# A change to a kernel

A Trainium2 kernel in raw Bass. Each change is traced through the code before it is run; then its result is given, and at the end why.

## The inputs

From the reference program:

~~~python
D_MODEL = 1024
BATCH = 1
SEQ = 256
DEPTH = 2
DEC_BATCH = 8
DEC_SEQ = 4
PAST_LEN = 2048
PAGE_SIZE = 128
N_BRANCH = 4
BRANCH_WIDTH = D_MODEL // N_BRANCH
EPS = 1e-6
GLA_HEADS = 4
GLA_HEAD_K = BRANCH_WIDTH // GLA_HEADS // 2
GLA_HEAD_V = BRANCH_WIDTH // GLA_HEADS
GLA_GATE_RANK = 16
GLA_GATE_TAU = 16.0
GLA_CHUNK = 32
MLA_HEADS = 4
MLA_NOPE_DIM = 64
MLA_ROPE_DIM = 32
MLA_V_DIM = BRANCH_WIDTH // MLA_HEADS
MLA_Q_LORA = 256
MLA_KV_LORA = 128
ROPE_THETA = 10000.0
Q_BLOCK = 128
RWKV_HEADS = 4
RWKV_HEAD = BRANCH_WIDTH // RWKV_HEADS
RWKV_DECAY_LORA = 64
RWKV_A_LORA = 64
RWKV_GATE_LORA = 128
RWKV_LN_EPS = 64e-5
MLSTM_HEADS = 4
MLSTM_HEAD_QK = BRANCH_WIDTH // MLSTM_HEADS
MLSTM_HEAD_V = BRANCH_WIDTH // MLSTM_HEADS
MLSTM_CHUNK = 64
MEM_LEN = 256
CA_HEADS = 4
CA_HEAD_DIM = D_MODEL // CA_HEADS
D_FF = 2816
CONV_W = 3
GLA_SIZES = (GLA_HEADS * GLA_HEAD_K, GLA_HEADS * GLA_HEAD_K, GLA_HEADS * GLA_HEAD_V, GLA_GATE_RANK, GLA_HEADS * GLA_HEAD_V)
~~~

The reference program's inputs, by name, type and shape:

~~~text
x_prompt: float32 [1, 256, 1024]
x_sample: float32 [8, 4, 1024]
mem_prompt: float32 [1, 256, 1024]
cache_ckv: float32 [2, 160, 128, 128]
cache_kpe: float32 [2, 160, 128, 32]
page_table: int32 [8, 16]
cache_mem_k: float32 [2, 8, 256, 4, 256]
cache_mem_v: float32 [2, 8, 256, 4, 256]
state_gla: float32 [2, 8, 4, 32, 64]
state_rwkv: float32 [2, 8, 4, 64, 64]
state_rwkv_shift: float32 [2, 8, 1024]
state_mlstm_c: float32 [2, 8, 4, 64, 64]
state_mlstm_n: float32 [2, 8, 4, 64]
state_mlstm_m: float32 [2, 8, 4]
state_conv: float32 [2, 8, 2, 2816]
norm_pre_mix: float32 [2, 1024]
norm_post_mix: float32 [2, 1024]
norm_pre_ca: float32 [2, 1024]
norm_post_ca: float32 [2, 1024]
norm_pre_ffn: float32 [2, 1024]
norm_post_ffn: float32 [2, 1024]
w_in: float32 [2, 1024, 7352]
gla_w_gate2: float32 [2, 16, 128]
gla_b_gate: float32 [2, 128]
gla_norm: float32 [2, 64]
mla_norm_q: float32 [2, 256]
mla_norm_kv: float32 [2, 128]
mla_w_uq: float32 [2, 256, 384]
mla_w_uk: float32 [2, 4, 128, 64]
mla_w_uv: float32 [2, 4, 128, 64]
rwkv_mu: float32 [2, 1024]
rwkv_w0: float32 [2, 256]
rwkv_w2: float32 [2, 64, 256]
rwkv_a0: float32 [2, 256]
rwkv_a2: float32 [2, 64, 256]
rwkv_g2: float32 [2, 128, 256]
rwkv_k_k: float32 [2, 256]
rwkv_k_a: float32 [2, 256]
rwkv_r_k: float32 [2, 4, 64]
rwkv_ln_w: float32 [2, 256]
rwkv_ln_b: float32 [2, 256]
mlstm_i_bias: float32 [2, 4]
mlstm_f_bias: float32 [2, 4]
mlstm_norm: float32 [2, 256]
w_branch: float32 [2, 4, 256, 1024]
w_out: float32 [2, 1024, 1024]
ca_norm_mem: float32 [2, 1024]
ca_w_q: float32 [2, 1024, 1024]
ca_w_k: float32 [2, 1024, 1024]
ca_w_v: float32 [2, 1024, 1024]
ca_w_o: float32 [2, 1024, 1024]
ffn_w_up: float32 [2, 1024, 5632]
ffn_conv_w: float32 [2, 3, 2816]
ffn_conv_b: float32 [2, 2816]
ffn_w_down: float32 [2, 2816, 1024]
~~~

## The kernel

This version passes the check below. Parts that the changes do not touch are left out, as marked.

~~~python
from contextlib import ExitStack
import numpy as np
import concourse.bass as bass
from concourse import mybir
F32 = mybir.dt.float32
I32 = mybir.dt.int32
ALU = mybir.AluOpType
ACT = mybir.ActivationFunctionType
AX = mybir.AxisListType
P = 128
D = 1024
KD = D // P
L = 2
TP, NB, TS = 256, 8, 4
# ... lines 15 to 76 left out
    tiles, at = [], 0
# ... lines 78 to 163 left out
for _n, _names in (
# ... lines 165 to 168 left out
        (4, "ca_max_s ca_p_s ca_pn_s ca_pt_s ca_pts ml_b ml_e ml_s ml_w mla_max_s mla_maxt mla_nm mla_ols mla_os mla_ot mla_p_s mla_pt_s "
# ... lines 170 to 187 left out
EACH.update({f"kv_full_pool{b}": 16 * POOL_PAGES[b] for b in range(NB)})
def program(nc, t_in, t_out):
    with ExitStack() as ctx:
# ... lines 191 to 199 left out
        def at(name, n=1):
            return S(name), n + PLACE.get(name, 0) + now[0] * EACH[SERIES.get(name, name)]
        def before(name, n=1):
# ... lines 203 to 220 left out
        ps = ctx.enter_context(nc.psum_tensor("banks", [P, 8, 512], F32))
# ... lines 222 to 435 left out
            def __init__(self, eng, chain):
                self.eng, self.chain, self.n = eng, chain, {}
            def __call__(self, ins, signal=None):
                name = SERIES.get(signal or self.chain, signal or self.chain)
                self.n[name] = self.n.get(name, 0) + 1
                own = self.n[name] - now[0] * EACH.get(name, 0)
                assert signal not in PLACE or 0 < own - PLACE[signal] <= TIMES[name], signal
                assert name == self.chain or 0 < own <= EACH[name], (name, own)
                ins.then_inc(S(name), 1)
                self.eng.wait_ge(S(name), self.n[name])
        dq = {}
        def dma(eng, name, dst, src):
            dq[name] = dq.get(name, 0) + 16
            eng.dma_start(dst, src).then_inc(S(name), 16)
        def dram(layer, name, group=t_in):
            return group[name][layer]
        def page_numbers(eng, b, parts):
            return [(p, eng.value_load(pages[0:1, b * PAGES + p:b * PAGES + p + 1], min_val=0, max_val=POOL - 1))
                    for p in range(PAGES) if p % 4 in parts]
        def cache(eng, layer, b, numbers, full="kv_full"):
            for p, page in numbers:
                src = t_in["pool"][layer, bass.ds(page, 1)].rearrange("g p a -> (g p) a")
                eng.dma_start(kv[b][p % 4][:, p // 4, :], src).then_inc(S(f"{full}{b}"), 16)
        with nc.Block() as block:
            @block.sync
            def _(sp):
                for k in range(KD):
                    sp.dma_start(X[:, k, :], t_in["x"][:, k, :]).then_inc(S(f"load_x{k}"), 16)
                sp.dma_start(pages[:, :], t_in["pages"]).then_inc(S("load_pages"), 16)
                for layer in range(L):
                    now[0] = layer
                    def slot(s):
                        if s >= RING:
                            sp.wait_ge(*at("gemm_done", slot_done(s - RING)))
                        elif layer:
                            sp.wait_ge(*before("gemm_done", slot_done(next(r for r in range(NSLOT - RING, NSLOT) if r % RING == s))))
                        sp.dma_start(ring[:, s % RING, :], t_in["w"][layer, s, :, :]).then_inc(S(f"slot_full{s % RING}"), 16)
                    for s in range(N_IN):
                        if s or layer:
                            slot(s)
                        if s == RING - 1:
                            if layer == 0:
                                sp.dma_start(con[:, NCON1:], t_in["const"][:, NCON1:]).then_inc(S("load_con"), 16)
                                sp.wait_ge(S("load_pages"), 16)
                            else:
                                sp.wait_ge(*before("gemm_done", len(TILES)))
                                sp.wait_ge(*before("stores_conv", 16))
                                sp.wait_ge(*before("post_ffn_done", KD))
                        for b, parts in {4: [(0, (0, 1, 2, 3))], 7: [(1, (0, 1, 2, 3))], 10: [(2, (3,))]}.get(s, []):
                            cache(sp, layer, b, page_numbers(sp, b, parts))
                    second, third = page_numbers(sp, 2, (0, 1, 2)), page_numbers(sp, 3, (3,))
                    sp.wait_ge(*at("gemm_done", slot_done(N_IN - 4)))
# ... lines 488 to 494 stand in the diff
                    cache(sp, layer, 5, half[1])
                    for s in range(N_IN, NSLOT):
                        if s in slot_after:
# ... lines 498 to 508 stand in the diff
                sp.wait_ge(S("store_y"), 16 * KD)
            @block.gpsimd
            def _(pool):
                dma(pool, "load_shift", r_hs[:, :, :], dram(0, "shift"))
                added = 0
                for layer in range(L):
                    now[0] = layer
                    def fold(norm):
                        nonlocal added
                        pool.wait_ge(*at(norm + "_sq", 1))
                        for k in range(1, KD):
                            pool.wait_ge(*at(norm + "_sq", k + 1))
                            ins = nc.gpsimd.tensor_tensor(SQ[:, 0, :], SQ[:, 0, :], SQ[:, k, :], ALU.add)
                            if k < KD - 1:
                                added += 1
                                ins.then_inc(S("square_added"), 1)
                                pool.wait_ge(S("square_added"), added)
                        ins.then_inc(S("rows_folded"), 1)
                    fold("pre_mix")
                    if layer == 0:
                        dma(pool, "load_mat", mat[:, :], dram(0, "mat"))
                        dma(pool, "load_gla", g_s0[:, :, :], dram(0, "gla"))
                        dma(pool, "load_m0", l_m0[0:4, :], dram(0, "ml_m"))
                    pool.wait_ge(*at("gla_state"))
                    if layer + 1 < L:
                        dma(pool, "load_shift", r_hs[:, :, :], dram(layer + 1, "shift"))
                    dma(pool, "stores", dram(layer, "gla_p", t_out), g_st[:, NCH, :])
                    dma(pool, "stores", dram(layer, "gla_s", t_out), g_s1[:, :, :])
                    pool.wait_ge(*at("mla_norm"))
                    dma(pool, "stores", dram(layer, "ckv", t_out), m_ck[:, :])
                    dma(pool, "stores", dram(layer, "kpe", t_out), m_kp[0:32, :])
                    if layer == 0:
# ... lines 541 to 558 stand in the diff
                    dma(pool, "load_ml", l_n0[:, :, :], dram(layer, "ml_n"))
                    pool.wait_ge(*at("ml_state"))
                    dma(pool, "stores_ml", dram(layer, "ml_c_s", t_out), l_c0[:, :, :])
                    dma(pool, "stores_ml", dram(layer, "ml_n_s", t_out), l_n0[:, :, :])
                    dma(pool, "stores_ml", dram(layer, "ml_c_p", t_out), l_cp[:, :, :])
                    dma(pool, "stores_ml", dram(layer, "ml_n_p", t_out), l_np[:, :])
                    dma(pool, "stores_ml", dram(layer, "ml_m_ps", t_out), l_mo[0:4, :])
                    pool.wait_ge(*at("stores_ml", 80))
                    pool.wait_ge(*at("ml_done"))
                    dma(pool, "load_rw", r_s0[:, :, :], dram(layer, "rwkv"))
                    pool.wait_ge(*at("rw_state"))
                    if layer + 1 < L:
                        dma(pool, "load_mat", mat[:, :], dram(layer + 1, "mat"))
                    dma(pool, "stores_rw", dram(layer, "rwkv_s", t_out), r_s0[:, :, :])
                    dma(pool, "stores_rw", dram(layer, "rwkv_p", t_out), r_st[:, :, :])
                    dma(pool, "stores_rw", dram(layer, "shift_ps", t_out), r_sh[:, :, :])
                    pool.wait_ge(*at("rw_done"))
                    pool.wait_ge(*at("stores_rw", 48))
                    dma(pool, "load_mem", c_mem[:, :, :], t_in["mem"])
                    for i in range(2 * NB):
                        if i == 6:
                            fold("pre_ca")
                            read_done(pool, "mem_v1")
                        elif i >= MEM_SLOTS:
                            j = i - MEM_SLOTS
                            pool.wait_ge(*at("ca_ss_s", j + 1) if j < NB else at("ca_o_s", j - NB + 1))
                        src = t_in["mem_k" if i < NB else "mem_v"][layer, i % NB]
                        dma(pool, f"ca_full{i % MEM_SLOTS}", c_kv[i % MEM_SLOTS][:, :], src)
                        if i == 6:
                            dma(pool, "stores_mem", dram(layer, "mem_kt", t_out), c_mkt[:, :, :])
                            dma(pool, "stores_mem", dram(layer, "mem_v", t_out), c_mv[:, :, :])
                    pool.wait_ge(*at("ca_oc_s"))
                    pool.wait_ge(*at("stores_mem", 32))
                    dma(pool, "load_conv", f_s[:, :, :], dram(layer, "conv"))
                    fold("pre_ffn")
                    if layer + 1 < L:
                        dma(pool, "load_gla", g_s0[:, :, :], dram(layer + 1, "gla"))
                        dma(pool, "load_m0", l_m0[0:4, :], dram(layer + 1, "ml_m"))
                    pool.wait_ge(*at("conv_state", KF))
                    dma(pool, "stores_conv", dram(layer, "conv_ps", t_out), f_o[:, :, :])
                    pool.wait_ge(*at("stores_conv", 16))
            @block.tensor
            def _(pe):
                for layer in range(L):
                    now[0] = layer
                    mm = nc.tensor.matmul
                    def add(out, lhs, rhs):
                        return mm(out, lhs, rhs, start=False, stop=True, skip_group_check=True)
                    def put(out, lhs, rhs):
                        return mm(out, lhs, rhs, start=True, stop=True, skip_group_check=True)
                    def turn(out, in_):
                        k = in_.shape[0]
                        return nc.tensor.transpose(out, in_, ident[0:k, 0:k])
# ... lines 612 to 658 left out
                    def mix(until):
                        for g, t, k in mixture[mixed[0]:until]:
                            d, n = t[1]
                            if k == 0:
                                bank_free(g)
                                if t[0] == "up" and d == 0 and n >= 2:
                                    pe.wait_ge(*at("ml_done" if n == 3 else "rw_done"))
                            slot_here(t[2] + k)
                            last = mm(ps[:, BANK[g], 0:N], block_of(t[2] + k), H[:, k, :] if t[0] == "gate" else O[:, 2 * n + k, :],
                                      start=k == 0, stop=k == t[3] - 1)
                            if k == t[3] - 1:
                                last.then_inc(S("gemm_done"), 1)
                        mixed[0] = until
# ... lines 672 to 799 left out
                            two = [(h, slice(32 * h, 32 * h + 32), ps[:, 2 * qt + h // 2, 256 * odd:256 * odd + nk])
                                   for h in (odd, 2 + odd)]
                            for h, r, out in two:
                                put(out, m_ql[:, h, q], m_ck[:, 0:nk])
                            for h, r, out in two:
                                last = add(out, m_qp[r, q], m_kp[r, 0:nk])
                        last.then_inc(S("mla_s"), 1)
                    fill(16)
                    for qt in range(2):
                        pe.wait_ge(*at("mla_pn", qt + 1))
                        for b in range(qt + 1):
                            for h in range(4):
                                last = turn(ps[:, 4 + b, h * P:(h + 1) * P], m_p[qt][:, h, b * P:(b + 1) * P])
                        last.then_inc(S("mla_pt"), 1)
                        fill(8)
                        pe.wait_ge(*at("mla_ptc", qt + 1))
                        for h in range(4):
                            for b in range(qt + 1):
                                last = mm(ps[:, qt, h * P:(h + 1) * P], m_cktok[:, b, :], m_pt[:, b, h, :],
                                          start=b == 0, stop=b == qt)
                        last.then_inc(S("mla_ol"), 1)
                        fill(4)
                    pe.wait_ge(*at("mla_qs"))
                    put(ps[:, 2, 0:P], ident, C("bias_own", P))
                    for b in range(NB):
                        g, f = b // 2, b % 2
                        add(ps[0:NS, 2, NS * g:NS * g + NS], m_qz[:, g, 32 * f:32 * f + 32], m_ck[:, TP:N])
                    for b in range(NB):
                        g, f = b // 2, b % 2
                        last = add(ps[0:NS, 2, NS * g:NS * g + NS], m_qpz[0:32, g, P * f:P * f + 32], m_kp[0:32, TP:N])
                    last.then_inc(S("mla_own"), 1)
                    def scores(b):
                        g, f = b // 2, b % 2
                        bank = S_BANK[g]
                        if b == 4:
                            pe.wait_ge(*at("mla_olc", 2))
                        pe.wait_ge(*at(f"kv_full{b}", 16 * (PAGES - POOL_PAGES[b])))
                        if POOL_PAGES[b]:
                            pe.wait_ge(*at(f"kv_full_pool{b}", 16 * POOL_PAGES[b]))
                        out = [ps[32 * j:32 * j + 32, bank, :].rearrange("p (i k) -> p i k", i=4) for j in range(4)]
                        for j in range(4):
                            mm(out[j], m_qz[:, g, 32 * f:32 * f + 32], turned(b, j), start=f == 0, stop=True, skip_group_check=True)
                        for k in range(0, P, 32):
                            for j in range(4):
                                last = add(out[j][:, :, k:k + 32], m_qpz[:, g, P * f + k:P * f + k + 32], rotary(b, j))
                        last.then_inc(S("page_scores"), 1)
                    def maxima(g):
                        if g == 1:
                            pe.wait_ge(*at("mla_olc", 2))
                        pe.wait_ge(*at("mla_top", g + 1))
                        turn(ps[0:1, TOP_BANK[g], 0:P], m_top[:, g:g + 1]).then_inc(S("mla_topt"), 1)
                    def maxima_back(g):
                        pe.wait_ge(*at("mla_max_s", g + 1))
# ... lines 853 to 858 stand in the diff
                    def values(g):
                        pe.wait_ge(*at("mla_pts", g + 1))
                        put(ps[:, 2, 384:385], C("sum_own", P), m_sums[:, 0:1])
                        add(ps[:, 2, 384:385], C("sum_own", P), m_sums[:, 1:2])
                        for b in (2 * g, 2 * g + 1):
                            c = P + P * (b % 2)
                            for i in range(4):
                                for j in range(4):
                                    r = slice(32 * j, 32 * j + 32)
                                    mm(ps[r, 2, c:c + P], m_pts[:, i, r], latents(b, j)[:, i, :],
                                       start=i == 0 and b % 2 == 0, stop=True, skip_group_check=True)
                            last = add(ps[0:NS, 2, c:c + P], m_pot[:, 0:NS], m_cktok[0:NS, 2, :])
                            last.then_inc(S("mla_pv"), 1)
                    def outputs(g):
                        pe.wait_ge(*at("mla_os", g + 1))
                        for f in range(2):
                            last = put(ps[:, 2, 16 * f:16 * f + 16], m_os[:, P * f:P * f + P], m_selr[:, 16 * f:16 * f + 16])
                        last.then_inc(S("mla_ot"), 1)
                    scores(0)
                    scores(1)
                    fill(4)
                    maxima(0)
                    scores(2)
                    maxima_back(0)
                    scores(3)
                    shares(0)
                    fill(4)
                    maxima(1)
                    values(0)
                    maxima_back(1)
                    fill(4)
                    outputs(0)
                    fill(2)
                    shares(1)
                    fill(4)
                    values(1)
                    fill(4)
                    outputs(1)
                    fill(6)
                    scores(4)
                    fill(4)
                    scores(5)
                    mix(3)
                    maxima(2)
                    mix(5)
                    maxima_back(2)
                    mix(6)
# ... lines 906 to 928 stand in the diff
                    for i, (c0, n) in enumerate(TT):
                        turn(ps[0:n, 0, i * 8:i * 8 + 4], l_g[0:4, c0:c0 + n])
                        turn(ps[0:n, 0, i * 8 + 4:i * 8 + 8], l_rows[0:4, L_WE + c0:L_WE + c0 + n])
                    for hp in range(2):
                        sel = C("sel_p", 2 * P, 4)[:, hp * P:(hp + 1) * P]
                        put(ps[:, 1 + hp, 0:N], sel, l_rows[0:4, L_EM:L_EM + N])
                        put(ps[:, 3, hp * NS:(hp + 1) * NS], sel, l_rows[0:4, L_WI:L_WI + NS])
                        put(ps[:, 3, 64 + hp * NB:64 + (hp + 1) * NB], sel, l_rows[0:4, L_SO:L_SO + NB])
                    for i, (c0, n) in enumerate(TT):
                        for hp in range(2):
                            c = i % 2 * 256 + hp * P
                            last = turn(ps[0:n, 4 + i // 2, c:c + P], PR[:, MK + hp, c0:c0 + n])
                    last.then_inc(S("ml_turned"), 1)
                    mix(20)
                    pe.wait_ge(*at("ml_k"))
                    for hp in range(2):
                        if hp:
                            pe.wait_ge(*at("ml_em"))
                        for h in (2 * hp, 2 * hp + 1):
                            bias = ps[:, (4, 5, 1, 2)[h], :]
                            sel = C("sel_h", 4 * P, 4)[:, h * P:(h + 1) * P]
                            put(bias[:, 0:128], ident, C("bias_m", 416)[:, 0:128])
                            add(bias[:, 256:416], ident, C("bias_m", 416)[:, 256:416])
                            add(bias[:, 0:256], sel, l_nm[0:4, 0:TP])
                            add(bias[:, 256:416], sel, l_nm[0:4, P:N]).then_inc(S("ml_b"), 1)
                        if hp:
                            mix(24)
                            pe.wait_ge(*at("ml_w", 2))
                        pair = [(ps[:, 3 * odd, :], PR[64 * odd:64 * odd + 64, MK + hp, :], PR[64 * odd:64 * odd + 64, MQ + hp, :])
                                for odd in range(2)]
                        for qk, k, q in pair:
                            put(qk[:, 0:256], k[:, 0:P], q[:, 0:TP])
                        for qk, k, q in pair:
                            put(qk[:, 256:384], k[:, P:TP], q[:, P:TP])
                        for qk, k, q in pair:
                            put(qk[0:NS, 384:416], k[:, TP:N], q[:, TP:N]).then_inc(S("ml_s"), 1)
                        mix(22 + 4 * hp)
                    pe.wait_ge(*at("ml_w", 4))
                    halves = [(h, slice(64 * (h % 2), 64 * (h % 2) + 64), h // 2) for h in range(4)]
                    def lhs(den, h, i, n):
                        return C("ones", 64, n) if den else VT[0:n, i, 256 + h * 64:256 + (h + 1) * 64]
                    sums = [(den, h, r, hp, ps[r, 3 * hp if den else 4 + hp, :]) for den in range(2) for h, r, hp in halves]
                    for den, h, r, hp, out in sums:
                        put(out[:, 0:P], lhs(den, h, 0, P), l_w[:, h, 0:P])
                    mix(26)
                    for den, h, r, hp, out in sums:
                        put(out[:, P:TP], lhs(den, h, 0, P), l_w[:, h, P:TP])
                    mix(28)
                    for den, h, r, hp, out in sums:
                        add(out[:, P:TP], lhs(den, h, 1, P), l_w[:, h, 256:384])
                    mix(30)
                    for den, h, r, hp, out in sums:
                        put(out[:, TP:N], lhs(den, h, 2, NS), l_w[0:NS, h, 384:416])
# ... lines 982 to 1207 left out
                    def mem_values(half, tok):
                        gemm(tiles_of(f"mem_v{half}")[tok][0], None, lhs=lambda k: c_mem[:, k, tok * P:(tok + 1) * P])
# ... lines 1210 to 1292 left out
            def _(act):
# ... lines 1294 to 1297 left out
                for layer in range(L):
# ... lines 1299 to 1340 left out
                    rms("pre_mix")
                    tables(SILU)
                    for g, t in tiles_of("in")[EARLY:]:
                        tile_ready(g)
                        j, src = t[1], ps[:, BANK[g], :]
                        if True:
                            step(A(PR[:, j, :], src[:, 0:N], ACT.Silu if j in (GR, GR + 1) else ACT.Copy), "bank_read_act")
                        if j == GR + 1:
                            tables(LOG_EXP)
                    late = iter(tiles_of("late"))
                    def late_out():
                        g, t = next(late)
                        tile_ready(g)
                        j, src = t[1], ps[:, BANK[g], :]
                        if j >= RW:
                            if j == RW:
                                wait("halo")
                            step(A(ext_prompt(RE[:, j - RW, :]), src[:, 0:TP], ACT.Copy))
                            copy(ext_sample(RE[:, j - RW, :]), per_batch(src[:, TP:N], TS), "bank_read_act")
                        else:
                            copy(PR[:, j, :], src[:, 0:N], "bank_read_act")
                    wait("gla_abs")
                    step(A(g_t3, g_t2, ACT.Exp))
                    step(A(g_t3, g_t3, ACT.Ln, bias=one), "gla_log")
                    for g, t in tiles_of("in_tok"):
                        if t[1] == 1:
                            wait("gla_cum")
                            step(A(g_eb, g_cum, ACT.Exp, scale=1.0 / 16))
                            step(A(g_enb, g_cum, ACT.Exp, scale=-1.0 / 16))
                            step(A(g_ebe, g_t2, ACT.Exp, scale=1.0 / 16), "gla_exp")
                        tile_ready(g)
                        if t[1] < 2:
                            copy(VT[:, t[1], :], ps[:, BANK[g], :], "bank_read_act")
                        else:
                            for j in range(4):
                                copy(VT[0:NS, 2, j * P:(j + 1) * P], ps[NS * j:NS * j + NS, BANK[g], 0:P],
                                     "bank_read_act" if j == 3 else None)
                    wait("bank_read_dve", EARLY)
                    step(A(m_sq, PR[:, CQ:CQ + 3, :], ACT.Square), "mla_sq")
                    late_out()
                    wait("gla_o")
                    step(A(SQ[:, 0:2, :], ps[:, 0:2, 0:N], ACT.Square), "gla_sq")
                    wait("gla_ss")
                    step(A(g_ra, ps[:, 2:4, 0:N], ACT.Ln, bias=eps, scale=1.0 / 64))
                    step(A(g_ra, g_ra, ACT.Exp, scale=-0.5), "gla_r")
                    wait("mla_ss")
                    step(A(m_rr[:, 0, :], ps[:, 4, 0:N], ACT.Ln, bias=eps, scale=1.0 / 256))
                    step(A(m_rr[:, 1, :], ps[:, 5, 0:N], ACT.Ln, bias=eps, scale=1.0 / 128))
                    step(A(m_rr, m_rr, ACT.Exp, scale=-0.5), "mla_r")
                    for i in range(3):
                        late_out()
                    wait("ml_abs")
                    step(A(l_t[0:4, :], l_t[0:4, :], ACT.Exp))
# ... lines 1394 to 1399 stand in the diff
                        for h in range(4):
# ... lines 1401 to 1407 stand in the diff
                        for b in range(qt + 1):
                            copy(m_pt[:, b, :, :], ps[:, 4 + b, :].rearrange("p (h t) -> p h t", h=4),
                                 "mla_ptc" if b == qt else None)
                        wait("mla_ol", qt + 1)
                        copy(m_ol[:, :, qt * P:(qt + 1) * P], ps[:, qt, :].rearrange("p (h t) -> p h t", h=4), "mla_olc")
                        late_out()
                    def exps(g):
                        wait("mla_nm", g + 1)
                        step(A(m_ps, ps[:, S_BANK[g], :], ACT.Exp, bias=m_top[:, g:g + 1], scale=SCALE_MLA, accum_out=m_sums[:, 0:1]))
                        step(A(m_po, m_own[:, NS * g:NS * g + NS], ACT.Exp, bias=m_top[:, g:g + 1], scale=SCALE_MLA,
                               accum_out=m_sums[:, 1:2]), "mla_p_s")
                    late_out()
                    wait("ml_rows")
                    step(A(l_rows[0:4, :], l_rows[0:4, :], ACT.Exp), "ml_exp")
                    exps(0)
                    late_out()
                    exps(1)
                    for i in range(3):
                        late_out()
                    exps(2)
                    exps(3)
                    wait("mla_o")
                    copy(O[:, 2:4, :], ps[:, 0:2, 0:N], "mla_done")
                    gates = enumerate(tiles_of("gate"))
                    def gates_made(*raw):
                        for gate in raw:
                            step(A(gate, gate, ACT.Sigmoid), "gate_made")
                    def gate_out(later=False):
                        k, (g, t) = next(gates)
                        if k >= 4:
                            wait("ml_ds")
                        if k >= 9:
                            wait("bank_read_dve", READ_NO[tiles_of("up")[k - 5][0]])
                        tile_ready(g)
                        step(A(gate_place(k), ps[:, BANK[g], 0:N], ACT.Copy if later else ACT.Sigmoid), "bank_read_act")
                        return gate_place(k)
                    raw_gates = [gate_out(later=True), gate_out(later=True)]
                    wait("ml_gw")
                    for h in range(4):
                        wait("ml_b", h + 1)
                        for a, b, i, n in ((0, 256, 0, P), (256, 384, 1, P), (384, 416, 2, NS)):
                            step(A(l_w[0:n, h, a:b], ps[0:n, (4, 5, 1, 2)[h], a:b], ACT.Exp, bias=l_gw[0:n, i * 8 + h:i * 8 + h + 1]),
                                 "ml_e" if i == 2 else None)
                    tables(SIGMOID)
                    gates_made(*raw_gates)
                    wait("rw_pm")
                    step(A(r_tw[0:64, :], SQ[0:64, 6, :], ACT.Tanh))
                    step(A(r_sg, SQ[:, 7, :], ACT.Sigmoid), "rw_tw")
                    step(A(PR[:, MO:MO + 2, :], PR[:, MO:MO + 2, :], ACT.Sigmoid))
                    gate_out()
                    gate_out()
                    tables(LOG_EXP)
                    raw_gates = [gate_out(later=True)]
# ... lines 1461 to 1562 left out
                    def mem_values(half, tok):
                        g, t = tiles_of(f"mem_v{half}")[tok]
                        tile_ready(g)
                        copy(c_mv[:, tok, half * 512:(half + 1) * 512], ps[:, BANK[g], :], "bank_read_act")
# ... lines 1567 to 1625 left out
            def _(dve):
                step = Steps(dve, "dve_step")
                for layer in range(L):
# ... lines 1629 to 1771 left out
                    step(v.tensor_tensor_scan(l_me[0:4, :], l_fe[0:4, :], l_ie[0:4, :], 0.0, ADD, MAX))
                    step(v.tensor_tensor_scan(l_b[0:4, :], C("reset_m", N, 4), l_x[0:4, :], 0.0, MUL, ADD))
                    tt(l_nm[0:4, 0:TP], l_b[0:4, 0:TP], ext_prompt(l_me[0:4]), SUB)
                    tt(smp(l_nm[0:4]), smp(l_b[0:4]), ext_sample(l_me[0:4]), SUB)
                    tt(l_g[0:4, 0:TP], ext_prompt(l_ie[0:4]), l_b[0:4, 0:TP], SUB)
                    tt(smp(l_g[0:4]), ext_sample(l_ie[0:4]), smp(l_b[0:4]), SUB)
                    rows = l_rows[0:4]
                    tt(rows[:, L_EM:L_EM + N], l_nm[0:4, :], l_b[0:4, :], SUB)
                    m0 = l_m0[0:4, :].rearrange("p (b o) -> p b o", o=1)
                    tt(per_batch(rows[:, L_WI:L_WI + NS], TS), smp(l_nm[0:4]), bc(m0, [4, NB, TS]), ADD)
                    ts(rows[:, L_WE:L_WE + TP], l_g[0:4, 0:TP], l_nm[0:4, TP - 1:TP], None, ADD)
                    nm_end = smp(l_nm[0:4])[:, :, TS - 1:TS]
                    tt(per_batch(rows[:, L_WE + TP:L_WE + N], TS), smp(l_g[0:4]), bc(nm_end, [4, NB, TS]), ADD)
                    copy(l_mo[0:4, 0:1], l_me[0:4, TP:TP + 1])
                    copy(l_mo[0:4, 1:1 + NB].rearrange("p (b o) -> p b o", o=1), ext_sample(l_me[0:4])[:, :, TS - 1:TS])
                    tt(rows[:, L_SO:L_SO + NB].rearrange("p (b o) -> p b o", o=1), m0, nm_end, ADD, "ml_rows")
                    wait("mla_own")
                    copy(m_own, ps[:, 2, 0:P])
                    step(v.tensor_reduce(m_otop, ps[:, 2, 0:P].rearrange("p (g k) -> p g k", k=NS), AX.X, MAX), "mla_own_max")
                    def page_tops(g):
                        wait("page_scores", 2 * g + 2)
                        step(v.tensor_reduce(m_top[:, g:g + 1], ps[:, S_BANK[g], :], AX.X, MAX))
                        tt(m_top[:, g:g + 1], m_top[:, g:g + 1], m_otop[:, g:g + 1], MAX, "mla_top")
                    def query_tops(g):
                        wait("mla_topt", g + 1)
                        step(v.tensor_reduce(m_tops, ps[0:1, TOP_BANK[g], 0:P].rearrange("p (k q) -> p q k", k=4), AX.X, MAX))
                        copy(m_row.rearrange("p (k q) -> p k q", k=4),
                             m_tops.rearrange("p (o q) -> p o q", o=1).broadcast_to([1, 4, 32]), "mla_max_s")
                    def tops_back(g):
                        wait("mla_maxt", g + 1)
                        ts(m_top[:, g:g + 1], ps[:, TOP_BANK[g], P:P + 1], -SCALE_MLA, None, MUL, signal="mla_nm")
                    def shares_turned(g):
                        wait("mla_pt_s", g + 1)
                        if g:
                            wait("mla_pv", 2 * g)
                        copy(m_pot, ps[0:NS, 2, 2 * P:3 * P])
                        copy(m_pts, ps[:, 3, :].rearrange("p (i r) -> p i r", i=4), "mla_pts")
                    def latent_sums(g):
                        wait("mla_pv", 2 * g + 2)
                        step(v.reciprocal(m_recs, ps[:, 2, 384:385]))
                        ts(m_selr, C("sel_own", 32), m_recs, None, MUL)
                        copy(m_os, ps[:, 2, P:3 * P], "mla_os")
                    def query_outputs(g):
                        wait("mla_ot", g + 1)
                        j = TP + 2 * TS * g
                        copy(m_ol[:, :, j:j + 2 * TS].rearrange("p h (f t) -> p h f t", f=2),
                             ps[:, 2, 0:32].rearrange("p (f h t) -> p h f t", f=2, h=4), "mla_ols")
                    for g in (0, 2):
                        page_tops(g)
                        query_tops(g)
                        tops_back(g)
                        shares_turned(g)
# ... lines 1824 to 1831 stand in the diff
                    wait("mla_done")
                    wait("ml_turned")
                    copy(l_gw[:, 0:16], ps[:, 0, 0:16])
                    copy(l_gw[0:NS, 16:24], ps[0:NS, 0, 16:24], "ml_gw")
                    for i, (c0, n) in enumerate(TT):
                        c = i % 2 * 256
                        for h0, nh, r0 in ((0, 4, 0),) if i < 2 else ((0, 4, 0), (2, 2, 64)):
                            tt(l_kw[r0:r0 + n, i, h0 * 64:(h0 + nh) * 64].rearrange("p (h k) -> p h k", h=nh),
                               ps[0:n, 4 + i // 2, c + h0 * 64:c + (h0 + nh) * 64].rearrange("p (h k) -> p h k", h=nh),
                               l_gw[0:n, i * 8 + 4 + h0:i * 8 + 4 + h0 + nh].rearrange("p (h o) -> p h o", o=1)
                               .broadcast_to([n, nh, 64]), MUL)
                    stt(l_qw, ps[:, 3, 0:2 * NS].rearrange("p (a b) -> p a b", a=2), 0.125, PR[:, MQ:MQ + 2, TP:N], MUL, MUL)
                    copy(l_so, ps[:, 3, 64:64 + 2 * NB].rearrange("p (a b) -> p a b", a=2), "ml_k")
                    copy(l_h, ps[:, 1:3, 0:N], "ml_em")
                    wait("load_ml", 32)
                    def spread(out, r0, src, signal=None):
                        tt(out[r0:r0 + NS].rearrange("p h (b v) -> p h b v", b=NB),
                           src.rearrange("p (h o v) -> p h o v", h=2, o=1).broadcast_to([NS, 2, NB, 64]),
                           C("batch", NB, NS).rearrange("p (o b u) -> p o b u", o=1, u=1)
                           .broadcast_to([NS, 2, NB, 64]), MUL, signal)
                    for hp in range(2):
                        spread(l_vb, 64 * hp, VT[0:NS, 2, 256 + hp * P:256 + (hp + 1) * P])
                    tt(l_nq.rearrange("p a (b t) -> p a b t", b=NB), l_qw.rearrange("p a (b t) -> p a b t", b=NB),
                       l_n0.rearrange("p a (b o) -> p a b o", o=1).broadcast_to([P, 2, NB, TS]), MUL)
                    ups = enumerate(tiles_of("up"))
                    def up_out():
                        k, (g, t) = next(ups)
                        d, n = t[1]
                        wait("gemm_done", g + 1)
                        if k in MADE_LATER:
                            wait("gate_made", MADE_LATER.index(k) + 1)
                        else:
                            wait("bank_read_act", gate_read(d, n))
                        tt(RS if n else mixed_rows[:, d, :], ps[:, BANK[g], 0:N], gate_place(k), MUL, "bank_read_dve")
                        if n:
                            tt(mixed_rows[:, d, :], mixed_rows[:, d, :], RS, ADD, "mixed" if n == 2 else None)
                        if k == MEM_SCALED_AT:
                            normed("mem", c_mem, c_rs)
                    tt(r_d, RE[:, :, 0:EXT - 1], RE[:, :, 1:EXT], SUB)
                    copy(r_sh[:, :, 0:1], RE[:, :, TP:TP + 1])
                    copy(r_sh[:, :, 1:1 + NB], RE[:, :, 1 + TP:EXT].rearrange("p a (b t) -> p a b t", t=1 + TS)[:, :, :, TS])
                    for h in range(4):
                        wait("ml_e", h + 1)
                        if h % 2 == 0:
                            wait("ml_s", h + 2)
                        qk = ps[:, 3 * (h % 2), :]
                        stt(l_w[:, h, 0:384], qk[:, 0:384], 0.125, l_w[:, h, 0:384], MUL, MUL)
                        stt(l_w[0:NS, h, 384:416], qk[0:NS, 384:416], 0.125, l_w[0:NS, h, 384:416], MUL, MUL, "ml_w")
                        for j in (2 * h, 2 * h + 1):
                            stt(SQ[:, j, 0:TP], r_d[:, j, 0:TP], V("mu", j), ext_prompt(RE[:, j, :]), MUL, ADD)
                            stt(smp(SQ[:, j, :]), per_batch(r_d[:, j, TP:EXT - 1], 1 + TS)[:, :, 1:1 + TS], V("mu", j),
                                ext_sample(RE[:, j, :]), MUL, ADD, "rw_pm" if j == 7 else None)
                    for i in range(3):
# ... lines 1885 to 2117 left out
def constants():
# ... lines 2119 to 2143 left out
    part, half, tok = row // 32, row // 16 % 2, row % TS
    group, key = np.arange(P)[None, :] // NS, np.arange(P)[None, :] % NS
    put("bias_own", np.where((part == 0) & (key // TS == 2 * group + half) & (key % TS <= tok), 0.0, NEG))
# ... lines 2147 to 2151 left out
        at = CON["sel_p"] + h // 2 * P + h % 2 * 64
        c[h, at:at + 64] = 1
    put("batch", (np.arange(NS)[:, None] // TS == np.arange(NB)[None, :]) * 1.0)
    half = 16
    freq = (np.float32(10000.0) ** (-np.arange(half, dtype=np.float32) / np.float32(half))).astype(np.float32)
# ... lines 2157 to 2287 left out
~~~

## The check

Each version is built for the chip and then run in the instruction-level simulator with its race detector on. The run must end, and the outputs must be finite and agree with the reference within bounds. A version can fail by a data race, a semaphore race, a deadlock, NaN or inf, wrong values, a read of memory that it has not written, or a refusal by the build. The simulator fills memory that was never written with NaN and refuses most reads of bytes that still belong to an earlier tile.

## Change 1, to the kernel above

~~~diff
--- before.py
+++ after.py
@@ -488,7 +488,7 @@
                     cache(sp, layer, 2, second)
                     sp.wait_ge(*at("gemm_done", slot_done(N_IN - 3)))
                     cache(sp, layer, 3, third)
-                    half = page_numbers(sp, 4, (0, 1)), page_numbers(sp, 5, (0, 1))
+                    half = [page_numbers(sp, b, (0, 1)) for b in range(4, NB)]
                     sp.wait_ge(*at("mla_pv", 1))
                     cache(sp, layer, 4, half[0])
                     sp.wait_ge(*at("mla_pv", 2))
@@ -498,11 +498,10 @@
                             sp.wait_ge(*at("mla_pv", slot_after[s] + 1))
                         slot(s)
                         if s == N_IN:
-                            half = page_numbers(sp, 6, (0, 1)), page_numbers(sp, 7, (0, 1))
                             sp.wait_ge(*at("mla_pv", 4))
-                            cache(sp, layer, 6, half[0])
+                            cache(sp, layer, 6, half[2])
                             sp.wait_ge(*at("gemm_done", slot_done(N_IN - 1)))
-                            cache(sp, layer, 7, half[1])
+                            cache(sp, layer, 7, half[3])
                 for k in range(KD):
                     sp.wait_ge(*at("post_ffn_done", k + 1))
                     sp.dma_start(t_out["y"][:, k, :], X[:, k, :]).then_inc(S("store_y"), 16)
@@ -541,18 +540,17 @@
                         pool.wait_ge(S("load_pages"), 16)
                     cache(pool, layer, 3, page_numbers(pool, 3, (0,)), "kv_full_pool")
                     third = page_numbers(pool, 3, (1, 2))
+                    half = [page_numbers(pool, b, (2, 3)) for b in range(4, NB)]
                     pool.wait_ge(*at("mla_ol", 2))
                     cache(pool, layer, 3, third, "kv_full_pool")
-                    half = page_numbers(pool, 4, (2, 3)), page_numbers(pool, 5, (2, 3))
                     pool.wait_ge(*at("mla_pv", 1))
                     cache(pool, layer, 4, half[0], "kv_full_pool")
                     pool.wait_ge(*at("mla_pv", 2))
                     cache(pool, layer, 5, half[1], "kv_full_pool")
-                    half = page_numbers(pool, 6, (2, 3)), page_numbers(pool, 7, (2, 3))
                     pool.wait_ge(*at("mla_pv", 4))
-                    cache(pool, layer, 6, half[0], "kv_full_pool")
+                    cache(pool, layer, 6, half[2], "kv_full_pool")
                     pool.wait_ge(*at("gemm_done", slot_done(N_IN - 1)))
-                    cache(pool, layer, 7, half[1], "kv_full_pool")
+                    cache(pool, layer, 7, half[3], "kv_full_pool")
                     pool.wait_ge(*at("mla_done"))
                     pool.wait_ge(*at("stores", 64))
                     dma(pool, "load_ml", l_c0[:, :, :], dram(layer, "ml_c"))
@@ -853,6 +851,8 @@
                         turn(ps[:, TOP_BANK[g], P:P + 1], m_row).then_inc(S("mla_maxt"), 1)
                     def shares(g):
                         pe.wait_ge(*at("mla_p_s", g + 1))
+                        if g % 2:
+                            pe.wait_ge(*at("mla_ols", g))
                         for i in range(4):
                             turn(ps[:, 3, i * P:(i + 1) * P], m_ps[:, i * P:(i + 1) * P])
                         turn(ps[0:NS, 2, 2 * P:3 * P], m_po).then_inc(S("mla_pt_s"), 1)
@@ -906,23 +906,24 @@
                     scores(6)
                     shares(2)
                     scores(7)
+                    mix(8)
                     maxima(3)
                     values(2)
                     maxima_back(3)
-                    mix(8)
+                    mix(9)
                     outputs(2)
-                    mix(10)
+                    mix(12)
                     shares(3)
-                    mix(12)
+                    mix(14)
                     values(3)
-                    mix(14)
+                    mix(15)
                     outputs(3)
-                    mix(16)
                     pe.wait_ge(*at("mla_ols", NB // 2))
                     for h in range(4):
                         hb = 64 * (h % 2)
                         last = put(ps[hb:hb + 64, h // 2, 0:N], M("uv", h * 64, (h + 1) * 64), m_ol[:, h, :])
                     last.then_inc(S("mla_o"), 1)
+                    mix(16)
                     pe.wait_ge(*at("ml_exp"))
                     read_done(pe, "late")
                     pe.wait_ge(*at("mla_done"))
@@ -1394,6 +1395,7 @@
                     step(A(l_t[0:4, :], l_t[0:4, :], ACT.Ln, bias=one[0:4, :]), "ml_log")
                     wait("mla_ql")
                     copy(m_ql, ps[:, 0:4, 0:N], "mla_qlc")
+                    late_out()
                     for qt in range(2):
                         nk = (qt + 1) * P
                         wait("mla_max", qt + 1)
@@ -1401,7 +1403,7 @@
                             c = h % 2 * 256
                             step(A(m_p[qt][:, h, 0:nk], ps[:, 2 * qt + h // 2, c:c + nk], ACT.Exp, bias=m_nm[qt][:, h:h + 1],
                                    scale=SCALE_MLA, accum_out=m_sum[qt][:, h:h + 1]), "mla_p" if h == 3 else None)
-                    for i in range(3):
+                    for i in range(2):
                         late_out()
                     for qt in range(2):
                         wait("mla_pt", qt + 1)
@@ -1824,8 +1826,8 @@
                         page_tops(g + 1)
                         query_tops(g + 1)
                         latent_sums(g)
+                        tops_back(g + 1)
                         query_outputs(g)
-                        tops_back(g + 1)
                         shares_turned(g + 1)
                         latent_sums(g + 1)
                         query_outputs(g + 1)
~~~

### Trace

1. The hunks, in order.
- SP: `half` becomes four `page_numbers` lists (b = 4 to 7), read before `mla_pv` 1. It touches `pages` and SP registers.
- SP: the second `half` is removed, and caches 6 and 7 use `half[2]`, `half[3]`.
- Pool: the same four-list `half` is read before the `mla_ol` wait, while `third` is pending.
- PE `shares(g)`: a new wait `at("mla_ols", g)` for odd g.
- PE: the `mix` limits move, and `mix(16)` goes after the `uv` matmuls into banks 0 and 1.
- ACT: one `late_out()` moves ahead of the `mla_max` loop.
- ACT: the following `range(3)` becomes `range(2)`.
- DVE: `tops_back(g + 1)` now comes before `query_outputs(g)`.

2. Indices and order of the caches. `range(4, NB)` gives 4, 5, 6, 7, so `half[2]` is batch 6 and `half[3]` is batch 7. The waits on `mla_pv` 1, 2, 4 and `gemm_done` stand before the same DMAs as before. `pages` is written by the `load_pages` DMA. SP waits for it at `s == RING - 1` of layer 0, and Pool waits at `pool.wait_ge(S("load_pages"), 16)`, above the moved line. The moved reads are covered.

3. Live values. PAST_LEN / PAGE_SIZE = 2048 / 128 gives PAGES = 16. Each part of `p % 4` holds 4 pages. Every `eng.value_load` yields a run-time value that stays live until its `bass.ds(page, 1)` DMA is issued.
- SP before: `second, third` is 12 + 4 = 16 values, `(0, 1, 2, 3)` is 16, and each `half` is 8 + 8 = 16. The peak is 16.
- SP after: `half` is 4 × 8 = 32 values, read after `second` and `third` are consumed.
- Pool before: `third` is 8, then 16, then 16. The peak is 16.
- Pool after: `third` (8) is consumed only after the `mla_ol` wait, so 8 + 32 = 40 values are live together.

Does the sequencer hold 32 or 40 such values, plus address temporaries? The Trainium skill does not say how many registers an engine has. The old code never exceeded 16 on either queue, though nothing printed says why. The new peak is 2 times the old one on SP and 2.5 times on Pool, repeated per layer. No printed line closes this. It stays open as a possible refusal at build, before any instruction runs.

4. DVE reorder, first group (g = 0). The new order is `latent_sums(0)`, `tops_back(1)`, `query_outputs(0)`, `shares_turned(1)`. PE runs `maxima(1)`, `values(0)`, `maxima_back(1)`, `outputs(0)`, `shares(1)`.
- `tops_back(1)` waits `mla_maxt` 2 from `maxima_back(1)`. That needs `mla_max_s` 2 from `query_tops(1)`, which is earlier on DVE.
- `outputs(0)` waits `mla_os` 1 from `latent_sums(0)`, also earlier.

No cycle forms here.

5. Bank 2 conflict from the reorder? Before, `mla_nm` 2 came after `query_outputs(0)`. That ordered the chain `exps(1)`, `mla_p_s` 2, `shares(1)` after DVE's read of `ps[:, 2, 0:32]`. That implicit order is gone, and `shares(1)` writes `ps[0:NS, 2, 2 * P:3 * P]` in the same bank. The Trainium skill, "PSUM — Partial Sum Buffer", states that different columns of one bank and quadrant still collide. The new line `pe.wait_ge(*at("mla_ols", g))` answers it: g = 1 waits for 1, the signal of `query_outputs(0)`, and g = 3 waits for 3, the signal of `query_outputs(2)`. `query_outputs(0)` needs only `mla_ot` 1 from `outputs(0)`, which precedes `shares(1)` on PE. Closed.

6. `tops_back(1)` can now overlap `outputs(0)`. It reads `ps[:, TOP_BANK[1], P:P + 1]` while PE writes bank 2. `TOP_BANK` is left out. A printed clue: `values(0)` accumulates in bank 2, and `latent_sums(0)` reads bank 2 with no order against `maxima_back(1)`, which writes TOP_BANK[1] right after `values(0)`. Had TOP_BANK[1] been 2, that write would race the read in the version that passed. So TOP_BANK[1] is not 2, and the same argument holds for TOP_BANK[3]. The write of `m_top[:, 1:2]` touches a column that `exps(0)` does not read.

`exps(1)` writes `m_sums` and `m_ps` after `mla_nm` 2. `values(0)` read `m_sums` before `mla_pv` 2, which `latent_sums(0)` awaited before `tops_back(1)`. `shares(0)` read `m_ps` before `mla_pt_s` 1, awaited in `shares_turned(0)`. Both are ordered.

7. The `mix` limits. The old sequence after `mix(6)` is 8, 10, 12, 14, 16, and the new one is 8, 9, 12, 14, 15, 16. The limits rise monotonically and end at 16, so every entry runs once. `gate_out` waits `ml_ds` from k = 4 and ACT drains gates only after `mla_done`. With H's KD = 8 steps per gate, entries 0 to 15 would be the two gate tiles of `raw_gates`; `mixture` itself is left out.

Entry 8 would then open the second gate, with `bank_free(g)`. It now runs after `maxima_back(3)`, earlier than before, when it followed `outputs(2)`. Its bank is then written while `tops_back(3)` reads TOP_BANK[3]. `BANK` and `TOP_BANK` are left out, so the overlap is not tested here. Entries 6 and 7 now precede `maxima(3)` and continue the first gate's bank.

Entry 15, with its `gemm_done` increment, now follows `mla_o`. ACT's `copy(O[:, 2:4, :], ps[:, 0:2, 0:N], "mla_done")` waits only `mla_o`, and `gate_out` comes after it, so nothing waits in a circle. The entry writes the gate's bank while ACT reads banks 0 and 1. That bank has been accumulating since entry 8, and the `put` into banks 0 and 1 already lay between gate write and gate read in the old order. A shared bank would have overwritten the gate there, so the banks differ.

8. ACT `late_out()`. The count is 1 + 2 = 3, as before, and `next(late)` keeps its order. The moved call is the fifth (1 + 3 before it). It waits `tile_ready(g)` before the `mla_p` signals. Does PE issue that tile before it blocks on something behind `mla_p`? PE runs `fill(16)` after `mla_s` and before `pe.wait_ge(*at("mla_pn", 1))`. The old code drained three tiles between the exps and `wait("mla_pt", 1)`. PE gives `mla_pt` 1 before `fill(8)`, and ACT only blocks on the first of those tiles. If the tile came from `fill(8)` or later it would wait on `mla_pn` 1, which follows `mla_p`, and that would hang. `fill` and the earlier PE calls are left out. Sixteen steps ahead of the `mla_pn` wait suggest the tile is complete by then, but the printed lines do not prove it.

9. Weighing. Steps 2, 4, 5 and 6 close on printed lines. The riskiest new access, `shares(1)` into bank 2, is closed by the `mla_ols` wait. Steps 7 and 8 leave a possible bank conflict and a possible hang, both resting on omitted lines. Step 3 shows a certain jump in live loaded values, to 32 on SP and 40 on Pool, against a limit that is not printed. If that limit is passed, the failure comes at build, on every schedule, ahead of the others. The forecast is a refusal by the build, held with moderate confidence, with a pass as the next most likely outcome.

Verdict before the run: the build refuses it (chance of passing: 40 in 100).

### Result

The version passed the check. It also gave the right result on a Trainium2 chip.

## Why change 1 passed

A near version failed with a data race:

~~~text
PsumBankConflict: PSUM bank conflict (core 0): DVE READ(banks) and the earlier PE WRITE(banks) both use PSUM bank 2, partitions 0-31, and nothing orders them: the earlier instruction is PE instruction #509 and engine DVE is only synchronized with PE instructions through #502.
Prior Instruction I-5141 :  PE Matmult out=[dt.float32@banks_set+1280:[[4096, 32], [1, 128]]] in=[dt.float32@constants_set+132:[[4244, 128], [1, 128]], dt.float32@squares_set+1152:[[2304, 128], [1, 32]]] start_tensor_calc=True stop_tensor_calc=True is_transpose=True tile_size=(128, 32) tile_position=(0, 0)  update:S[mla_pt_s]++1
[cut]
~~~

From that version to this one:

~~~diff
--- before.py
+++ after.py
@@ -852,4 +852,6 @@
                     def shares(g):
                         pe.wait_ge(*at("mla_p_s", g + 1))
+                        if g % 2:
+                            pe.wait_ge(*at("mla_ols", g))
                         for i in range(4):
                             turn(ps[:, 3, i * P:(i + 1) * P], m_ps[:, i * P:(i + 1) * P])
~~~

The weakest place was PSUM bank 2 after the DVE reorder. In the old order `tops_back(g + 1)` followed `query_outputs(g)`, so the chain `mla_nm`, `exps`, `mla_p_s`, `shares` put PE's `turn(ps[0:NS, 2, 2 * P:3 * P], m_po)` behind DVE's read of `ps[:, 2, 0:32]`. With the two calls swapped, that chain no longer passes through the read.

The added `pe.wait_ge(*at("mla_ols", g))` for odd g restores the order: `shares(1)` waits for count 1 from `query_outputs(0)`, and `shares(3)` waits for count 3 from `query_outputs(2)`.

The near version lacks this wait. Its message names I-5141, a transpose of 32 partitions by 128 columns that increments `mla_pt_s`, which is that `turn`. The DVE read is cut from the message. The printed order leaves the copy in `query_outputs` as the only read of bank 2 between `tops_back(g + 1)`, whose `mla_nm` precedes the `turn`, and the wait on `mla_pt_s` in `shares_turned(g + 1)`. The columns differ, 256 to 383 against 0 to 31. The deciding rule comes from the Trainium skill, "PSUM — Partial Sum Buffer": two engines on one bank and quadrant collide even on disjoint columns. The message applies the same rule, bank 2, partitions 0-31. No chip run of the near version is shown.

The 32 and 40 values loaded ahead were accepted by the build, and the chip run was right.

The trace in hindsight. Step 9 went wrong. Step 3 counted correctly, 4 × 8 = 32 on SP and 8 + 32 = 40 on Pool. Step 9 still ranked it first: "If that limit is passed, the failure comes at build". It assumed a limit between 16 and 40 only because the old code peaked at 16. No printed line, constant or assertion states such a limit, so the point supported no refusal, while step 5 had closed the real risk on the `mla_ols` wait.

Step 7 places entry 8 correctly: it ran after `outputs(2)` in `mix(10)` and now runs in `mix(9)`, before `outputs(2)`; only its split into two gates rests on the omitted `mixture`. Step 8's sentence that ACT "only blocks on the first of those tiles" is false, since every `late_out` calls `tile_ready(g)`.

To carry over. When two calls on one engine are swapped in raw Bass, list the semaphore chains that ran through the old order, and check that the accesses to each PSUM bank and quadrant they kept apart are still ordered, by an explicit wait or by another chain of waits, even for disjoint columns. A resource limit that is assumed only because the old code peaked lower does not outrank such a traced result.
